# A change to a kernel

A Trainium2 kernel in Tile for eight cores. Each change is traced through the code before it is run; then its result is given, and at the end why.

## The reference

~~~python
import math
import jax, jax.numpy as jnp
from jax import lax
import numpy as np
D_MODEL = 1024
BATCH = 1
SEQ = 2048
DEPTH = 1
D_PLE = 256
A_HEADS = 4
A_DK = 128
A_DV = 128
A_WIDTH = A_HEADS * A_DK
B_HEADS = 8
B_DH = 64
B_WIDTH = B_HEADS * B_DH
D_MIX = A_WIDTH + B_WIDTH
IN_WIDTHS = (A_WIDTH, A_WIDTH, A_HEADS * A_DV, A_HEADS * A_DV,
             B_WIDTH, B_WIDTH, B_WIDTH, B_WIDTH)
D_IN = sum(IN_WIDTHS)
CHUNK = 64
Q_BLOCK = 128
EPS = 1e-6
kernel_name = "hymba_hgrn2_stickbreaking_trunk"
def rmsnorm(x, g):
    xf = x.astype(jnp.float32)
    y = xf * lax.rsqrt(jnp.mean(xf * xf, axis=-1, keepdims=True) + EPS)
    return (y * g.astype(jnp.float32)).astype(x.dtype)
def head_rmsnorm(o, g):
    B_, S_, H, d = o.shape
    y = o * lax.rsqrt(jnp.mean(o * o, axis=-1, keepdims=True) + EPS)
    return y.reshape(B_, S_, H * d) * g.astype(jnp.float32)
def hgrn2_chunkwise(q, k, v, log_f):
    B_, S_, H, dk = q.shape
    dv = v.shape[-1]
    n = S_ // CHUNK
    def to_chunks(t):
        return t.reshape(B_, n, CHUNK, H, t.shape[-1]).transpose(1, 0, 3, 2, 4)
    causal = jnp.tril(jnp.ones((CHUNK, CHUNK), dtype=bool))[:, :, None]
    def step(state, inp):
        qc, kc, vc, gc = inp
        b = jnp.cumsum(gc, axis=2)
        diff = b[:, :, :, None, :] - b[:, :, None, :, :]
        decay = jnp.where(causal, jnp.exp(jnp.where(causal, diff, 0.0)), 0.0)
        scores = jnp.einsum('bhtk,bhtsk,bhsk->bhts', qc, decay, kc)
        o = (jnp.einsum('bhts,bhsv->bhtv', scores, vc)
             + jnp.einsum('bhtk,bhkv->bhtv', qc * jnp.exp(b), state))
        b_last = b[:, :, -1:, :]
        state = (jnp.exp(b_last[:, :, 0, :, None]) * state
                 + jnp.einsum('bhsk,bhsv->bhkv', kc * jnp.exp(b_last - b), vc))
        return state, o
    s0 = jnp.zeros((B_, H, dk, dv), jnp.float32)
    _, o = lax.scan(step, s0, (to_chunks(q), to_chunks(k), to_chunks(v), to_chunks(log_f)))
    return o.transpose(1, 0, 3, 2, 4).reshape(B_, S_, H, dv)
def stick_breaking(q, k, v):
    S_ = q.shape[2]
    scale = B_DH ** -0.5
    outs = []
    for blk in range(S_ // Q_BLOCK):
        t0 = blk * Q_BLOCK
        t1 = t0 + Q_BLOCK
        z = jnp.einsum('bhtd,bhsd->bhts', q[:, :, t0:t1], k[:, :, :t1]) * scale
        mask = jnp.arange(t1)[None, :] < (t0 + jnp.arange(Q_BLOCK))[:, None]
        log_1m = jnp.where(mask, -jax.nn.softplus(z), 0.0)
        log_rest = lax.cumsum(log_1m, axis=3, reverse=True) - log_1m
        w = jnp.where(mask, jnp.exp(jax.nn.log_sigmoid(z) + log_rest), 0.0)
        outs.append(jnp.einsum('bhts,bhsd->bhtd', w, v[:, :, :t1]))
    return jnp.concatenate(outs, axis=2)
def mixer_layer(h, norm_g, w_in, a_norm_g, b_norm_g, w_out, lb):
    B_, S_, _ = h.shape
    f32 = jnp.float32
    u = rmsnorm(h, norm_g)
    proj = jnp.einsum('bsd,de->bse', u, w_in)
    a_q, a_f, a_i, a_g, b_q, b_k, b_v, b_g = jnp.split(
        proj, [int(c) for c in np.cumsum(IN_WIDTHS)[:-1]], axis=-1)
    lb = lb.astype(f32)
    k_a = (1.0 - lb) * jax.nn.sigmoid(-a_f.astype(f32))
    log_f = jnp.log1p(-k_a)
    q_a = jax.nn.silu(a_q.astype(f32))
    hd = lambda t, d: t.reshape(B_, S_, A_HEADS, d)
    o_a = hgrn2_chunkwise(hd(q_a, A_DK), hd(k_a, A_DK), hd(a_i.astype(f32), A_DV), hd(log_f, A_DK))
    o_a = head_rmsnorm(o_a, a_norm_g) * jax.nn.silu(a_g.astype(f32))
    to_heads = lambda t: t.astype(f32).reshape(B_, S_, B_HEADS, B_DH).transpose(0, 2, 1, 3)
    o_b = stick_breaking(to_heads(b_q), to_heads(b_k), to_heads(b_v)).transpose(0, 2, 1, 3)
    o_b = head_rmsnorm(o_b, b_norm_g) * jax.nn.silu(b_g.astype(f32))
    y = jnp.concatenate([o_a, o_b], axis=-1).astype(h.dtype)
    return h + jnp.einsum('bse,ed->bsd', y, w_out)
def setup_float32(seed: int = 0) -> dict:
    key = jax.random.key(0)
    ks = jax.random.split(key, 14)
    f32 = jnp.float32
    nrm = lambda k, shape, s: jax.random.normal(k, shape, f32) * s
    return {
        "x": nrm(ks[0], (BATCH, SEQ, D_MODEL), 1.0),
        "p": nrm(ks[1], (DEPTH, BATCH, SEQ, D_PLE), 1.0),
        "norm_mix": 1.0 + nrm(ks[2], (DEPTH, D_MODEL), 0.02),
        "w_in": nrm(ks[3], (DEPTH, D_MODEL, D_IN), D_MODEL ** -0.5),
        "a_out_norm": 1.0 + nrm(ks[4], (DEPTH, A_HEADS * A_DV), 0.02),
        "b_out_norm": 1.0 + nrm(ks[5], (DEPTH, B_WIDTH), 0.02),
        "w_out": nrm(ks[6], (DEPTH, D_MIX, D_MODEL), 0.5 * D_MIX ** -0.5),
        "lb_logits": nrm(ks[7], (DEPTH, A_WIDTH), 0.1),
        "ple_gate_norm": 1.0 + nrm(ks[8], (DEPTH, D_MODEL), 0.02),
        "w_ple_gate": nrm(ks[9], (DEPTH, D_MODEL, D_MODEL), D_MODEL ** -0.5),
        "w_ple_proj": nrm(ks[10], (DEPTH, D_PLE, D_MODEL), D_PLE ** -0.5),
        "ple_post_norm": 1.0 + nrm(ks[11], (DEPTH, D_MODEL), 0.02),
        "final_norm": 1.0 + nrm(ks[12], (D_MODEL,), 0.02),
    }
def reference_float32(x, p, norm_mix, w_in, a_out_norm, b_out_norm, w_out, lb_logits,
              ple_gate_norm, w_ple_gate, w_ple_proj, ple_post_norm, final_norm):
    sm = jax.nn.softmax(lb_logits.astype(jnp.float32), axis=0)
    lower_bounds = jnp.cumsum(sm, axis=0) - sm[0:1]
    h = x
    for i in range(DEPTH):
        h = mixer_layer(h, norm_mix[i], w_in[i], a_out_norm[i], b_out_norm[i], w_out[i], lower_bounds[i])
        pe = rmsnorm(jnp.einsum('bsc,cd->bsd', p[i], w_ple_proj[i]), ple_post_norm[i])
        gate = jax.nn.sigmoid(jnp.einsum('bsd,de->bse', rmsnorm(h, ple_gate_norm[i]), w_ple_gate[i]))
        h = h + gate * pe
    return rmsnorm(h, final_norm)
_first_inputs = setup_float32
def setup_float32(seed=0):
    import zlib
    import numpy as np
    out = dict(_first_inputs(seed))
    spreads = {}
    factors = {}
    for name, (base, spread) in spreads.items():
        noise = np.random.default_rng([zlib.crc32(name.encode()), seed]).standard_normal(out[name].shape)
        drawn = base * np.exp(spread * noise) if base else spread * noise
        out[name] = __import__('jax').numpy.asarray(drawn.astype(out[name].dtype))
    for name, factor in factors.items():
        out[name] = (out[name] * factor).astype(out[name].dtype)
    return out
_narrow_inputs = setup_float32
def setup_float32(seed=0):
    out = dict(_narrow_inputs(seed))
    wider = {'norm_mix': 7.94,
     'a_out_norm': 12.0,
     'b_out_norm': 12.0,
     'ple_gate_norm': 12.0,
     'ple_post_norm': 6.91,
     'final_norm': 3.25}
    for name, times in wider.items():
        mean = out[name].mean()
        out[name] = (mean + times * (out[name] - mean)).astype(out[name].dtype)
    return out
_drawn_inputs = setup_float32
def setup_float32(seed=0):
    import zlib
    import numpy as np
    out = dict(_drawn_inputs(seed))
    spreads = {}
    factors = {}
    for name, (base, spread) in spreads.items():
        noise = np.random.default_rng([zlib.crc32(name.encode()), seed]).standard_normal(out[name].shape)
        drawn = base * np.exp(spread * noise) if base else spread * noise
        out[name] = __import__('jax').numpy.asarray(drawn.astype(out[name].dtype))
    for name, factor in factors.items():
        out[name] = (out[name] * factor).astype(out[name].dtype)
    return out
def setup_inputs():
    return {k: jnp.asarray(v).astype(jnp.bfloat16) for k, v in setup_float32(0).items()}
def reference(**inputs):
    out = reference_float32(**{k: v.astype(jnp.float32) for k, v in inputs.items()})
    return jax.tree.map(lambda v: v.astype(jnp.bfloat16), out)
~~~

## The kernel

This version passes the check below.

~~~python
import ml_dtypes
import numpy as np
import concourse.bass as bass
import concourse.tile as tile
from concourse import mybir
F32 = mybir.dt.float32
BF = mybir.dt.bfloat16
I32 = mybir.dt.int32
U8 = mybir.dt.uint8
ACT = mybir.ActivationFunctionType
ALU = mybir.AluOpType
AX = mybir.AxisListType
PSUM = bass.MemoryType.PSUM
RG = [list(range(8))]
EPS = 1e-6
def input_shard_spec():
    return {}
def _tables():
    p = np.arange(128)[:, None]
    ident = (p == np.arange(128)[None, :]).astype(np.float32)
    neg = np.where(np.arange(128)[None, :] >= p, -1e30, 0.0).astype(np.float32)
    masks = []
    for l in range(7):
        b = 1 << l
        m = np.arange(64 // b)[:, None] * (2 * b) + np.zeros((1, b), int)
        m = m.reshape(1, 64)
        masks.append(((p >= m) & (p < m + b)).astype(np.uint8))
    return np.concatenate([ident, neg], axis=1).astype(ml_dtypes.bfloat16), np.concatenate(masks, axis=1)
def kernel(tc, ins, outs):
    nc = tc.nc
    V, S, G, PE = nc.vector, nc.scalar, nc.gpsimd, nc.tensor
    pid = nc.partition_id()
    half = pid % 2
    head = pid // 2
    tab_np, mask_np = _tables()
    table = nc.inline_tensor(tab_np, name="ktab")
    mtable = nc.inline_tensor(mask_np, name="kmask")
    flags = nc.inline_tensor(
        np.repeat((np.arange(8) % 2).astype(np.float32)[:, None], 128, axis=1), name="kflag"
    )
    with (
        tc.tile_pool(name="cst", bufs=1) as cst,
        tc.tile_pool(name="bp", bufs=2) as bp,
        tc.tile_pool(name="sm", bufs=4) as sm,
        tc.tile_pool(name="pz", bufs=3, space=PSUM) as pz,
        tc.tile_pool(name="pt", bufs=2, space=PSUM) as ptp,
        tc.tile_pool(name="pm", bufs=2, space=PSUM) as pm,
        tc.tile_pool(name="po", bufs=1, space=PSUM) as po,
    ):
        early_cm = tc.tile_pool(name="early", bufs=1)
        early = early_cm.__enter__()
        wk = early
        xr = cst.tile([128, 2, 1024], BF, name="xr")
        nc.sync.dma_start(out=xr[:, 0, :], in_=ins["x"][0, bass.ds(pid * 128, 128), :])
        nc.sync.dma_start(out=xr[:, 1, :], in_=ins["x"][0, bass.ds(pid * 128 + 1024, 128), :])
        tabs = cst.tile([128, 256], BF, name="tabs")
        nc.scalar.dma_start(out=tabs[:], in_=table[:])
        ident = tabs[:, 0:128]
        negm = tabs[:, 128:256]
        gk = cst.tile([128, 24], BF, name="gk")
        nc.scalar.dma_start(out=gk[:, 16:24], in_=ins["norm_mix"][0, :].rearrange("(k p) -> p k", p=128))
        wB = early.tile([128, 8, 4, 64], BF, name="wB")
        for s in range(4):
            nc.sync.dma_start(
                out=wB[:, :, s, :],
                in_=ins["w_in"][0, :, bass.ds(pid * 64 + (2048 + 512 * s), 64)].rearrange("(k p) n -> p k n", p=128),
            )
        zero = cst.tile([128, 1], F32, name="zero")
        V.memset(zero[:], 0.0)
        def rsqrt(ssq, scale, n):
            m = sm.tile([128, n], F32, name="rs_m")
            V.tensor_scalar(out=m[:], in0=ssq, scalar1=0.5 * scale, scalar2=0.5 * EPS, op0=ALU.mult, op1=ALU.add)
            yi = sm.tile([128, n], I32, name="rs_y")
            V.tensor_scalar(out=yi[:], in0=m[:].bitcast(I32), scalar1=-0.5, scalar2=float(0x5EF759DF), op0=ALU.mult, op1=ALU.add)
            y = yi[:].bitcast(F32)
            t = sm.tile([128, n], F32, name="rs_t")
            for _ in range(2):
                if n == 1:
                    V.scalar_tensor_tensor(out=t[:], in0=y, scalar=y, in1=m[:], op0=ALU.mult, op1=ALU.mult)
                else:
                    V.tensor_tensor(out=t[:], in0=y, in1=y, op=ALU.mult)
                    V.tensor_tensor(out=t[:], in0=t[:], in1=m[:], op=ALU.mult)
                V.scalar_tensor_tensor(out=y, in0=t[:], scalar=-1.5, in1=y, op0=ALU.add, op1=ALU.mult)
            return yi
        uT = cst.tile([128, 2, 8, 8, 128], BF, name="uT")
        uTm = early.tile([128, 2, 8, 128], BF, name="uTm")
        junk = cst.tile([128, 1024], BF, name="junk")
        for hf in range(2):
            ssq = sm.tile([128, 1], F32, name="ssq")
            S.activation(junk[:], xr[:, hf, :], ACT.Square, accum_out=ssq[:])
            rs = rsqrt(ssq[:], 1.0 / 1024, 1)
            u = wk.tile([128, 1024], BF, name="u")
            V.tensor_scalar(out=u[:], in0=xr[:, hf, :], scalar1=rs[:].bitcast(F32), scalar2=None, op0=ALU.mult)
            pt = pm.tile([128, 8, 128], BF, name="ps")
            for k in range(8):
                PE.transpose(pt[:, k, :], u[:, k * 128:(k + 1) * 128], ident)
            V.tensor_tensor(out=uTm[:, hf], in0=pt[:], in1=gk[:, 16:24].unsqueeze(2).to_broadcast([128, 8, 128]), op=ALU.mult)
            with tc.collective(replica_groups=RG, shared_outs=[uT[:, hf]], sems=1, stream=f"u{hf}") as cc:
                (recv,) = cc.sems
                cc.remote_dma_broadcast_einops(uT[:, hf], uTm[:, hf], remote_sem=recv, repeat="R p k t -> S p R k t")
                cc.wait_inc(recv, 16, acquire=[uT[:, hf]])
        wA = early.tile([128, 8, 4, 128], BF, name="wA")
        for s in range(4):
            V.tensor_copy(wA[:, 0, s, 0:1], uTm[:, 1, 0, 0:1])
            nc.sync.dma_start(
                out=wA[:, :, s, :],
                in_=ins["w_in"][0, :, bass.ds(head * 128 + 512 * s, 128)].rearrange("(k p) n -> p k n", p=128),
            )
        flag = cst.tile([128, 1], F32, name="flag")
        nc.sync.dma_start(out=flag[:], in_=flags[bass.ds(pid, 1), :].rearrange("a p -> p a"))
        mask = cst.tile([128, 7, 64], U8, name="mask")
        nc.sync.dma_start(out=mask[:].rearrange("p a b -> p (a b)"), in_=mtable[:])
        nc.sync.dma_start(out=gk[:, 0:4], in_=ins["a_out_norm"][0, :].rearrange("(k p) -> p k", p=128))
        nc.sync.dma_start(out=gk[:, 4:8], in_=ins["b_out_norm"][0, :].rearrange("(k p) -> p k", p=128))
        nc.sync.dma_start(out=gk[:, 8:16], in_=ins["ple_gate_norm"][0, :].rearrange("(k p) -> p k", p=128))
        qT = cst.tile([64, 2048], BF, name="qT")
        kT = cst.tile([64, 2048], BF, name="kT")
        vB = cst.tile([128, 16, 64], BF, name="vB")
        gB = cst.tile([128, 16, 64], BF, name="gB")
        def proj_b(hf):
            for g in range(2):
                ps = pm.tile([128, 512], F32, name="ps")
                for k in range(8):
                    PE.matmul(
                        ps[:].rearrange("p (r t) -> p r t", r=4),
                        lhsT=wB[:, k, 0:2, :].rearrange("p a b -> p (a b)"),
                        rhs=uT[:, hf, 4 * g:4 * g + 4, k, :],
                        start=(k == 0), stop=(k == 7),
                    )
                c0 = hf * 1024 + g * 512
                V.tensor_copy(qT[:, c0:c0 + 512], ps[0:64, :])
                S.copy(kT[:, c0:c0 + 512], ps[64:128, :])
            for g in range(2):
                ps = pm.tile([128, 4, 2, 64], F32, name="ps")
                for r in range(4):
                    for k in range(8):
                        PE.matmul(
                            ps[:, r].rearrange("p a b -> p (a b)"),
                            lhsT=uT[:, hf, 4 * g + r, k, :],
                            rhs=wB[:, k, 2:4, :].rearrange("p a b -> p (a b)"),
                            start=(k == 0), stop=(k == 7),
                        )
                i0 = hf * 8 + g * 4
                V.tensor_copy(vB[:, i0:i0 + 4, :], ps[:, :, 0, :])
                sg = wk.tile([128, 4, 64], BF, name="sgB")
                S.activation(sg[:], ps[:, :, 1, :], ACT.Sigmoid)
                V.tensor_tensor(out=gB[:, i0:i0 + 4, :], in0=ps[:, :, 1, :], in1=sg[:], op=ALU.mult)
        def fold():
            for k in range(8):
                S.activation(wo[:, k, :], wo[:, k, :], ACT.Copy, scale=gkf[:, k:k + 1])
            for k in range(8):
                S.activation(wg[:, k, :], wg[:, k, :], ACT.Copy, scale=gkf[:, 8 + k:9 + k])
        pe = cst.tile([128, 2, 1024], BF, name="pe")
        def pe_rows():
            for hf in range(2):
                pt = pm.tile([128, 2, 128], BF, name="ps")
                for k in range(2):
                    PE.transpose(pt[:, k, :], pr[:, hf, k * 128:(k + 1) * 128], ident)
                pT = wk.tile([128, 2, 128], BF, name="pT")
                V.tensor_copy(pT[:], pt[:])
                pes = wk.tile([128, 1024], F32, name="pes")
                ssq = sm.tile([128, 2], F32, name="ssq2")
                for n in range(2):
                    sl = slice(n * 512, n * 512 + 512)
                    ps = pm.tile([128, 512], F32, name="ps")
                    for k in range(2):
                        PE.matmul(ps[:], lhsT=pT[:, k, :], rhs=wp[:, k, sl], start=(k == 0), stop=(k == 1))
                    S.copy(pes[:, sl], ps[:])
                    S.activation(junk[:, 0:512], pes[:, sl], ACT.Square, accum_out=ssq[:, n:n + 1])
                V.tensor_tensor(out=ssq[:, 0:1], in0=ssq[:, 0:1], in1=ssq[:, 1:2], op=ALU.add)
                rs = rsqrt(ssq[:, 0:1], 1.0 / 1024, 1)
                V.scalar_tensor_tensor(out=pe[:, hf, :], in0=pes[:], scalar=rs[:].bitcast(F32), in1=gpost[:], op0=ALU.mult, op1=ALU.mult)
        NC = 4
        Cb = [bp.tile([128, 2049], F32, name=f"C{a}", bufs=1) for a in range(NC)]
        for a in range(NC):
            V.memset(Cb[a][:, 2048:2049], 1.0)
        yB = [cst.tile([128, 8, 64], BF, name=f"yB{a}") for a in range(2)]
        yBr = [cst.tile([128, 8, 64], BF, name=f"yBr{a}") for a in range(2)]
        def b_tile(i, cnt, o_ps):
            n = 128 * (i + 1)
            C = Cb[cnt % NC]
            base = 2048 - n
            for hi in range(n, 0, -512):
                lo = max(hi - 512, 0)
                m = hi - lo
                zc = pz.tile([128, 512], F32, name="z")
                PE.matmul(zc[:, 0:m], lhsT=qT[:, i * 128:(i + 1) * 128], rhs=kT[:, lo:hi], start=True, stop=hi < n)
                if hi == n:
                    PE.matmul(zc[:, m - 128:m], lhsT=ident, rhs=negm, start=False, stop=True)
                S.activation(C[:, base + lo:base + hi], zc[:, 0:m], ACT.Sigmoid, scale=-0.125)
                init = 1.0 if hi == n else C[:, base + hi:base + hi + 1]
                V.tensor_tensor_scan(out=C[:, base + lo:base + hi][:, ::-1], data0=C[:, base + lo:base + hi][:, ::-1],
                                     data1=zero[:].to_broadcast([128, m]), initial=init, op0=ALU.mult, op1=ALU.add)
                w = bp.tile([128, 512], BF, name="w", bufs=4)
                G.tensor_tensor(out=w[:, 0:m], in0=C[:, base + lo + 1:base + hi + 1], in1=C[:, base + lo:base + hi], op=ALU.subtract)
                j0, j1 = lo // 128, hi // 128
                pt = ptp.tile([128, 4, 128], BF, name="pt")
                for j in range(j0, j1):
                    PE.transpose(pt[:, j - j0, :], w[:, (j - j0) * 128:(j - j0 + 1) * 128], ident)
                wT = bp.tile([128, 4, 128], BF, name="wT", bufs=4)
                S.copy(wT[:, 0:j1 - j0, :], pt[:, 0:j1 - j0, :])
                for j in range(j0, j1):
                    PE.matmul(o_ps, lhsT=wT[:, j - j0, :], rhs=vB[:, j, :],
                              start=(hi == n and j == j0), stop=(lo == 0 and j == j1 - 1))
        def b_finish(tiles, st, o4):
            sq = bp.tile([128, 4, 64], F32, name="sqB")
            S.activation(sq[:], o4[:], ACT.Square)
            ssq = sm.tile([128, 4], F32, name="ssq4")
            V.reduce_sum(ssq[:], sq[:], axis=AX.X)
            rs = rsqrt(ssq[:], 1.0 / 64, 4)
            V.tensor_tensor(out=sq[:], in0=o4[:], in1=rs[:].bitcast(F32).unsqueeze(2).to_broadcast([128, 4, 64]), op=ALU.mult)
            i0 = tiles[0]
            V.tensor_tensor(out=yB[st][:, i0 % 8:i0 % 8 + 4, :], in0=sq[:], in1=gB[:, i0:i0 + 4, :], op=ALU.mult)
        def post(st):
            yT = wk.tile([128, 8, 128], BF, name="yT")
            pa = pm.tile([128, 4, 128], BF, name="ps")
            for k in range(4):
                PE.transpose(pa[:, k, :], yAr[:, 2 * k + st, :], ident)
            S.copy(yT[:, 0:4, :], pa[:])
            pb = ptp.tile([128, 4, 128], BF, name="pt")
            for k in range(4):
                PE.transpose(pb[:, k, :], yBr[st][:, 2 * k:2 * k + 2, :].rearrange("p a b -> p (a b)"), ident)
            V.tensor_copy(yT[:, 4:8, :], pb[:])
            h = wk.tile([128, 1024], F32, name="h")
            hb = wk.tile([128, 1024], BF, name="hb")
            hT = wk.tile([128, 8, 128], BF, name="hT")
            ssq = sm.tile([128, 2], F32, name="ssq2")
            ps2 = [pm.tile([128, 512], F32, name="ps") for _ in range(2)]
            for ks in (range(0, 4), range(4, 8)):
                for n in range(2):
                    for k in ks:
                        PE.matmul(ps2[n][:], lhsT=yT[:, k, :], rhs=wo[:, k, n * 512:(n + 1) * 512],
                                  start=(k == 0), stop=(k == 7))
            for n in range(2):
                sl = slice(n * 512, n * 512 + 512)
                V.tensor_tensor(out=h[:, sl], in0=ps2[n][:], in1=xr[:, st, sl], op=ALU.add)
                S.copy(hb[:, sl], h[:, sl])
                pt = ptp.tile([128, 4, 128], BF, name="pt")
                for k in range(4):
                    PE.transpose(pt[:, k, :], hb[:, (4 * n + k) * 128:(4 * n + k + 1) * 128], ident)
                V.tensor_copy(hT[:, 4 * n:4 * n + 4, :], pt[:])
                S.activation(junk[:, sl], h[:, sl], ACT.Square, accum_out=ssq[:, n:n + 1])
            V.tensor_tensor(out=ssq[:, 0:1], in0=ssq[:, 0:1], in1=ssq[:, 1:2], op=ALU.add)
            rs = rsqrt(ssq[:, 0:1], 1.0 / 1024, 1)
            gt = wk.tile([128, 1024], BF, name="gt")
            ssq = sm.tile([128, 2], F32, name="ssq2")
            ps2 = [pm.tile([128, 512], F32, name="ps") for _ in range(2)]
            for ks in (range(0, 4), range(4, 8)):
                for n in range(2):
                    for k in ks:
                        PE.matmul(ps2[n][:], lhsT=hT[:, k, :], rhs=wg[:, k, n * 512:(n + 1) * 512],
                                  start=(k == 0), stop=(k == 7))
            for n in range(2):
                sl = slice(n * 512, n * 512 + 512)
                S.activation(gt[:, sl], ps2[n][:], ACT.Sigmoid, scale=rs[:].bitcast(F32))
                V.tensor_tensor(out=gt[:, sl], in0=gt[:, sl], in1=pe[:, st, sl], op=ALU.mult)
                V.tensor_tensor(out=h[:, sl], in0=h[:, sl], in1=gt[:, sl], op=ALU.add)
                S.activation(junk[:, sl], h[:, sl], ACT.Square, accum_out=ssq[:, n:n + 1])
            V.tensor_tensor(out=ssq[:, 0:1], in0=ssq[:, 0:1], in1=ssq[:, 1:2], op=ALU.add)
            rs = rsqrt(ssq[:, 0:1], 1.0 / 1024, 1)
            ob = wk.tile([128, 1024], BF, name="ob")
            V.scalar_tensor_tensor(out=ob[:], in0=h[:], scalar=rs[:].bitcast(F32), in1=gfin[:], op0=ALU.mult, op1=ALU.mult)
            return ob
        def out_rows(st, ob):
            og = uT[:, st].rearrange("p r k t -> p r (k t)")
            with tc.collective(replica_groups=RG, shared_outs=[og], sems=1, stream=f"o{st}") as cc:
                (recv,) = cc.sems
                cc.remote_dma_broadcast_einops(og, ob[:], remote_sem=recv, repeat="R p f -> S p R f")
                cc.wait_inc(recv, 16, acquire=[og])
            nc.sync.dma_start(out=outs[0][0, st * 1024:(st + 1) * 1024, :].rearrange("(r p) d -> p r d", p=128), in_=og)
        def send_yB(st):
            with tc.collective(replica_groups=RG, shared_outs=[yBr[st][:]], sems=1, stream=f"yB{st}") as cc:
                (recv,) = cc.sems
                cc.remote_dma_broadcast_einops(yBr[st][:], yB[st][:], remote_sem=recv, rearrange="R p S f -> S p R f")
                cc.wait_inc(recv, 16, acquire=[yBr[st][:]])
        def group(tiles):
            o4 = po.tile([128, 4, 64], F32, name="o4")
            for i in tiles:
                b_tile(i, cnt[0], o4[:, i % 4, :])
                cnt[0] += 1
                yield
            b_finish(tiles, tiles[0] // 8, o4)
        cnt = [0]
        order = tc.manual_schedule(engines={mybir.EngineType.Pool})
        order.__enter__()
        proj_b(0)
        with tc.high_priority(-100):
            proj_b(1)
        pr = cst.tile([128, 2, 256], BF, name="pr")
        wp = cst.tile([128, 2, 1024], BF, name="wp")
        gpost = cst.tile([128, 1024], BF, name="gpost")
        gfin = cst.tile([128, 1024], BF, name="gfin")
        wo = cst.tile([128, 8, 1024], BF, name="wo")
        wg = cst.tile([128, 8, 1024], BF, name="wg")
        def late_load(dst, src):
            V.tensor_copy(dst[tuple([slice(None)] + [0] * (len(dst.shape) - 2) + [slice(0, 1)])], gB[:, 4, 0:1])
            nc.sync.dma_start(out=dst, in_=src)
        late_load(pr[:, 0, :], ins["p"][0, 0, bass.ds(pid * 128, 128), :])
        late_load(pr[:, 1, :], ins["p"][0, 0, bass.ds(pid * 128 + 1024, 128), :])
        late_load(wp[:], ins["w_ple_proj"][0].rearrange("(k p) n -> p k n", p=128))
        late_load(gpost[:], ins["ple_post_norm"][0, :].partition_broadcast(128))
        for w, src in ((wo, "w_out"), (wg, "w_ple_gate")):
            for k in range(0, 8, 2):
                late_load(w[:, k:k + 2, :], ins[src][0, k * 128:(k + 2) * 128, :].rearrange("(k p) n -> p k n", p=128))
        late_load(gfin[:], ins["final_norm"][:].partition_broadcast(128))
        gkf = cst.tile([128, 16], F32, name="gkf")
        V.tensor_copy(gkf[:], gk[:, 0:16])
        for _ in group([0, 1, 2, 3]):
            pass
        for _ in group([4, 5, 6, 7]):
            pass
        send_yB(0)
        qP = cst.tile([128, 1024], BF, name="qP")
        kX = cst.tile([128, 1024], BF, name="kX")
        q0 = cst.tile([128, 1024], BF, name="q0")
        fT = cst.tile([128, 1024], F32, name="fT")
        vA = cst.tile([128, 8, 128], BF, name="vA")
        gA = cst.tile([128, 8, 128], BF, name="gA")
        for g in range(2):
            sl = slice(g * 512, g * 512 + 512)
            psq = pm.tile([128, 512], F32, name="ps")
            psf = pm.tile([128, 512], F32, name="ps")
            for w, ps in ((0, psq), (1, psf)):
                for k in range(8):
                    PE.matmul(
                        ps[:].rearrange("p (a r t) -> p a r t", a=1, r=4),
                        lhsT=wA[:, k, w, :],
                        rhs=uT[:, bass.ds(half, 1), 4 * g:4 * g + 4, k, :],
                        start=(k == 0), stop=(k == 7),
                    )
            sg = wk.tile([128, 512], BF, name="sgA")
            S.activation(sg[:], psq[:], ACT.Sigmoid)
            V.tensor_tensor(out=q0[:, sl], in0=psq[:], in1=sg[:], op=ALU.mult)
            S.activation(kX[:, sl], psf[:], ACT.Sigmoid, scale=-1.0)
            S.activation(fT[:, sl], psf[:], ACT.Sigmoid)
        for c2 in range(4):
            ps = pm.tile([128, 2, 2, 128], F32, name="ps")
            for r in range(2):
                for k in range(8):
                    PE.matmul(
                        ps[:, r].rearrange("p a b -> p (a b)"),
                        lhsT=uT[:, bass.ds(half, 1), 2 * c2 + r, k, :].rearrange("p a t -> p (a t)"),
                        rhs=wA[:, k, 2:4, :].rearrange("p a b -> p (a b)"),
                        start=(k == 0), stop=(k == 7),
                    )
            cs = slice(2 * c2, 2 * c2 + 2)
            V.tensor_copy(vA[:, cs, :], ps[:, :, 0, :])
            sg = wk.tile([128, 2, 128], BF, name="sgA")
            S.activation(sg[:], ps[:, :, 1, :], ACT.Sigmoid)
            V.tensor_tensor(out=gA[:, cs, :], in0=ps[:, :, 1, :], in1=sg[:], op=ALU.mult)
        early_cm.__exit__(None, None, None)
        late_cm = tc.tile_pool(name="late", bufs=1)
        wk = late_cm.__enter__()
        sc = cst.tile([128, 1024], BF, name="sc")
        for g in range(2):
            ps = pm.tile([128, 4, 128], F32, name="ps")
            for c in range(4):
                cc_ = slice((4 * g + c) * 128, (4 * g + c + 1) * 128)
                PE.matmul(ps[:, c, :], lhsT=kX[:, cc_], rhs=q0[:, cc_], start=True, stop=True)
            V.tensor_tensor(out=sc[:, g * 512:(g + 1) * 512].rearrange("p (c t) -> p c t", c=4), in0=ps[:],
                            in1=ident.unsqueeze(1).to_broadcast([128, 4, 128]), op=ALU.mult)
        V.tensor_tensor(out=qP[:], in0=q0[:], in1=fT[:], op=ALU.mult)
        T = fT
        for l in range(7):
            b = 1 << l
            n = 1024 // (2 * b)
            qv = qP[:].rearrange("p (n two b) -> p n two b", two=2, b=b)
            kv = kX[:].rearrange("p (n two b) -> p n two b", two=2, b=b)
            scv = sc[:].rearrange("p (c m two b) -> p c m two b", c=8, two=2, b=b)
            Tv = T[:].rearrange("p (n two) -> p n two", two=2)
            Tb = cst.tile([128, 2 * n], BF, name=f"Tb{l}")
            S.copy(Tb[:], T[:])
            Tbv = Tb[:].rearrange("p (n two) -> p n two", two=2)
            ps = pm.tile([128, 8, 64], F32, name="ps")
            m = 64 // b
            for c in range(8):
                PE.matmul(ps[:, c, :].rearrange("p (m b) -> p m b", b=b), lhsT=kX[:, c * 128:(c + 1) * 128],
                          rhs=qv[:, c * m:(c + 1) * m, 1, :], start=True, stop=True)
            for c in range(0, 8, 8):
                V.copy_predicated(
                    sc[:].rearrange("p (n two b) -> p n two b", two=2, b=b)[:, :, 1, :],
                    mask[:, l, :].unsqueeze(1).to_broadcast([128, 8, 64]),
                    ps[:].rearrange("p c (m b) -> p (c m) b", b=b),
                )
            V.tensor_tensor(out=qv[:, :, 1, :], in0=qv[:, :, 1, :], in1=Tbv[:, :, 0:1].to_broadcast([128, n, b]), op=ALU.mult)
            V.tensor_tensor(out=kv[:, :, 0, :], in0=kv[:, :, 0, :], in1=Tbv[:, :, 1:2].to_broadcast([128, n, b]), op=ALU.mult)
            Tn = cst.tile([128, n], F32, name=f"T{l}")
            V.tensor_tensor(out=Tn[:], in0=Tv[:, :, 0], in1=Tv[:, :, 1], op=ALU.mult)
            T = Tn
        kN = cst.tile([128, 8, 128], BF, name="kN")
        pt = pm.tile([128, 8, 128], BF, name="ps")
        for c in range(8):
            PE.transpose(pt[:, c, :], kX[:, c * 128:(c + 1) * 128], ident)
        S.copy(kN[:], pt[:])
        dS = [pm.tile([128, 4, 128], F32, name="ps") for _ in range(2)]
        for c in range(8):
            PE.matmul(dS[c // 4][:, c % 4, :], lhsT=kN[:, c, :], rhs=vA[:, c, :], start=True, stop=True)
        St = cst.tile([128, 9, 128], F32, name="St")
        D = cst.tile([128, 8], F32, name="D")
        V.memset(St[:, 0, :], 0.0)
        V.memset(D[:, 0:1], 1.0)
        for c in range(8):
            V.scalar_tensor_tensor(out=St[:, c + 1, :], in0=St[:, c, :], scalar=T[:, c:c + 1], in1=dS[c // 4][:, c % 4, :], op0=ALU.mult, op1=ALU.add)
            if c < 7:
                V.tensor_tensor(out=D[:, c + 1:c + 2], in0=D[:, c:c + 1], in1=T[:, c:c + 1], op=ALU.mult)
        Sl = cst.tile([128, 128], BF, name="Sl")
        V.tensor_copy(Sl[:], St[:, 8, :])
        Sall = cst.tile([128, 8, 128], BF, name="Sall")
        hi = group([12, 13, 14, 15])
        next(hi)
        next(hi)
        with tc.collective(replica_groups=RG, shared_outs=[Sall[:]], sems=1, stream=f"S") as cc:
            (recv,) = cc.sems
            cc.remote_dma_broadcast_einops(Sall[:], Sl[:], remote_sem=recv, repeat="R p f -> S p R f")
            cc.wait_inc(recv, 16, acquire=[Sall[:]])
        S0 = cst.tile([128, 128], F32, name="S0")
        V.tensor_scalar(out=S0[:], in0=Sall[:, bass.ds(head * 2, 1), :].rearrange("p a f -> p (a f)"), scalar1=flag[:], scalar2=None, op0=ALU.mult)
        Sb = cst.tile([128, 8, 128], BF, name="Sb")
        for c in range(8):
            V.scalar_tensor_tensor(out=Sb[:, c, :], in0=S0[:], scalar=D[:, c:c + 1], in1=St[:, c, :], op0=ALU.mult, op1=ALU.add)
        yA = cst.tile([128, 8, 128], BF, name="yA")
        for g in range(2):
            ps = pm.tile([128, 4, 128], F32, name="ps")
            for c in range(4):
                cc_ = slice((4 * g + c) * 128, (4 * g + c + 1) * 128)
                PE.matmul(ps[:, c, :], lhsT=sc[:, cc_], rhs=vA[:, 4 * g + c, :], start=True, stop=False)
                PE.matmul(ps[:, c, :], lhsT=qP[:, cc_], rhs=Sb[:, 4 * g + c, :], start=False, stop=True)
            sq = wk.tile([128, 4, 128], F32, name="sqA")
            S.activation(sq[:], ps[:], ACT.Square)
            ssq = sm.tile([128, 4], F32, name="ssq4")
            V.reduce_sum(ssq[:], sq[:], axis=AX.X)
            rs = rsqrt(ssq[:], 1.0 / 128, 4)
            V.tensor_tensor(out=sq[:], in0=ps[:], in1=rs[:].bitcast(F32).unsqueeze(2).to_broadcast([128, 4, 128]), op=ALU.mult)
            V.tensor_tensor(out=yA[:, 4 * g:4 * g + 4, :], in0=sq[:], in1=gA[:, 4 * g:4 * g + 4, :], op=ALU.mult)
        yAr = cst.tile([128, 8, 128], BF, name="yAr")
        next(hi)
        with tc.collective(replica_groups=RG, shared_outs=[yAr[:]], sems=1, stream=f"yA") as cc:
            (recv,) = cc.sems
            cc.remote_dma_broadcast_einops(yAr[:], yA[:], remote_sem=recv, rearrange="R p S f -> S p R f")
            cc.wait_inc(recv, 16, acquire=[yAr[:]])
        with tc.high_priority(-600):
            fold()
            pe_rows()
        next(hi)
        next(hi, None)
        ob = post(0)
        for _ in group([8, 9, 10, 11]):
            pass
        send_yB(1)
        out_rows(0, ob)
        out_rows(1, post(1))
        order.__exit__(None, None, None)
        late_cm.__exit__(None, None, None)
~~~

## The check

Each version is built for the chip and then run in the instruction-level simulator with its race detector on. The run must end, and the outputs must be finite and agree with the reference within bounds. A version can fail by a data race, a semaphore race, a deadlock, NaN or inf, wrong values, a read of memory that it has not written, or a refusal by the build. The simulator fills memory that was never written with NaN and refuses most reads of bytes that still belong to an earlier tile. Tile gives a tile its slot at its first write; tiles of one tag take their slots in the order in which the code first writes them, while other ready work may be reordered; a deadlock over slots is found when the kernel is built.

## Change 1, to the kernel above

~~~diff
--- before.py
+++ after.py
@@ -1,3 +1,4 @@
+import itertools
 import ml_dtypes
 import numpy as np
 import concourse.bass as bass
@@ -19,13 +20,13 @@
     p = np.arange(128)[:, None]
     ident = (p == np.arange(128)[None, :]).astype(np.float32)
     neg = np.where(np.arange(128)[None, :] >= p, -1e30, 0.0).astype(np.float32)
+    eye = (p % 64 == np.arange(64)[None, :]).astype(np.float32)
     masks = []
-    for l in range(7):
+    for l in range(6):
         b = 1 << l
-        m = np.arange(64 // b)[:, None] * (2 * b) + np.zeros((1, b), int)
-        m = m.reshape(1, 64)
-        masks.append(((p >= m) & (p < m + b)).astype(np.uint8))
-    return np.concatenate([ident, neg], axis=1).astype(ml_dtypes.bfloat16), np.concatenate(masks, axis=1)
+        m = (np.arange(32 // b)[:, None] * (2 * b) + np.zeros((1, b), int)).reshape(1, 32)
+        masks.append(((p % 64 >= m) & (p % 64 < m + b)).astype(np.uint8))
+    return np.concatenate([ident, neg, eye], axis=1).astype(ml_dtypes.bfloat16), np.concatenate(masks, axis=1)
 def kernel(tc, ins, outs):
     nc = tc.nc
     V, S, G, PE = nc.vector, nc.scalar, nc.gpsimd, nc.tensor
@@ -53,10 +54,11 @@
         xr = cst.tile([128, 2, 1024], BF, name="xr")
         nc.sync.dma_start(out=xr[:, 0, :], in_=ins["x"][0, bass.ds(pid * 128, 128), :])
         nc.sync.dma_start(out=xr[:, 1, :], in_=ins["x"][0, bass.ds(pid * 128 + 1024, 128), :])
-        tabs = cst.tile([128, 256], BF, name="tabs")
+        tabs = cst.tile([128, 320], BF, name="tabs")
         nc.scalar.dma_start(out=tabs[:], in_=table[:])
         ident = tabs[:, 0:128]
         negm = tabs[:, 128:256]
+        eye = tabs[:, 256:320]
         gk = cst.tile([128, 24], BF, name="gk")
         nc.scalar.dma_start(out=gk[:, 16:24], in_=ins["norm_mix"][0, :].rearrange("(k p) -> p k", p=128))
         wB = early.tile([128, 8, 4, 64], BF, name="wB")
@@ -65,8 +67,20 @@
                 out=wB[:, :, s, :],
                 in_=ins["w_in"][0, :, bass.ds(pid * 64 + (2048 + 512 * s), 64)].rearrange("(k p) n -> p k n", p=128),
             )
+        wo = cst.tile([128, 8, 1024], BF, name="wo")
+        wg = cst.tile([128, 8, 1024], BF, name="wg")
+        uTm = wo[:, 0:2, :].rearrange("p a (k t) -> p a k t", k=8)
+        wp = wg[:, 0:2, :]
+        gpost = wg[:, 2, :]
+        pr = wg[:, 3, 0:512].rearrange("p (a c) -> p a c", a=2)
+        nc.sync.dma_start(out=pr[:, 0, :], in_=ins["p"][0, 0, bass.ds(pid * 128, 128), :])
+        nc.sync.dma_start(out=pr[:, 1, :], in_=ins["p"][0, 0, bass.ds(pid * 128 + 1024, 128), :])
+        nc.sync.dma_start(out=wp, in_=ins["w_ple_proj"][0].rearrange("(k p) n -> p k n", p=128))
+        nc.sync.dma_start(out=gpost, in_=ins["ple_post_norm"][0, :].partition_broadcast(128))
+        warm = cst.tile([128, 1], F32, name="warm")
         zero = cst.tile([128, 1], F32, name="zero")
         V.memset(zero[:], 0.0)
+        S.activation(warm[:], zero[:], ACT.Sigmoid)
         def rsqrt(ssq, scale, n):
             m = sm.tile([128, n], F32, name="rs_m")
             V.tensor_scalar(out=m[:], in0=ssq, scalar1=0.5 * scale, scalar2=0.5 * EPS, op0=ALU.mult, op1=ALU.add)
@@ -83,7 +97,6 @@
                 V.scalar_tensor_tensor(out=y, in0=t[:], scalar=-1.5, in1=y, op0=ALU.add, op1=ALU.mult)
             return yi
         uT = cst.tile([128, 2, 8, 8, 128], BF, name="uT")
-        uTm = early.tile([128, 2, 8, 128], BF, name="uTm")
         junk = cst.tile([128, 1024], BF, name="junk")
         for hf in range(2):
             ssq = sm.tile([128, 1], F32, name="ssq")
@@ -108,11 +121,12 @@
             )
         flag = cst.tile([128, 1], F32, name="flag")
         nc.sync.dma_start(out=flag[:], in_=flags[bass.ds(pid, 1), :].rearrange("a p -> p a"))
-        mask = cst.tile([128, 7, 64], U8, name="mask")
+        mask = cst.tile([128, 6, 32], U8, name="mask")
+        V.memset(mask[:, 0, 0:1], 0)
         nc.sync.dma_start(out=mask[:].rearrange("p a b -> p (a b)"), in_=mtable[:])
-        nc.sync.dma_start(out=gk[:, 0:4], in_=ins["a_out_norm"][0, :].rearrange("(k p) -> p k", p=128))
-        nc.sync.dma_start(out=gk[:, 4:8], in_=ins["b_out_norm"][0, :].rearrange("(k p) -> p k", p=128))
-        nc.sync.dma_start(out=gk[:, 8:16], in_=ins["ple_gate_norm"][0, :].rearrange("(k p) -> p k", p=128))
+        for k, src in ((0, "a_out_norm"), (4, "b_out_norm"), (8, "ple_gate_norm")):
+            n = 8 if k == 8 else 4
+            nc.sync.dma_start(out=gk[:, k:k + n], in_=ins[src][0, :].rearrange("(k p) -> p k", p=128))
         qT = cst.tile([64, 2048], BF, name="qT")
         kT = cst.tile([64, 2048], BF, name="kT")
         vB = cst.tile([128, 16, 64], BF, name="vB")
@@ -158,18 +172,18 @@
                     PE.transpose(pt[:, k, :], pr[:, hf, k * 128:(k + 1) * 128], ident)
                 pT = wk.tile([128, 2, 128], BF, name="pT")
                 V.tensor_copy(pT[:], pt[:])
-                pes = wk.tile([128, 1024], F32, name="pes")
                 ssq = sm.tile([128, 2], F32, name="ssq2")
+                ps2 = [pm.tile([128, 512], F32, name="ps") for _ in range(2)]
                 for n in range(2):
                     sl = slice(n * 512, n * 512 + 512)
-                    ps = pm.tile([128, 512], F32, name="ps")
                     for k in range(2):
-                        PE.matmul(ps[:], lhsT=pT[:, k, :], rhs=wp[:, k, sl], start=(k == 0), stop=(k == 1))
-                    S.copy(pes[:, sl], ps[:])
-                    S.activation(junk[:, 0:512], pes[:, sl], ACT.Square, accum_out=ssq[:, n:n + 1])
+                        PE.matmul(ps2[n][:], lhsT=pT[:, k, :], rhs=wp[:, k, sl], start=(k == 0), stop=(k == 1))
+                    S.activation(junk[:, 0:512], ps2[n][:], ACT.Square, accum_out=ssq[:, n:n + 1])
                 V.tensor_tensor(out=ssq[:, 0:1], in0=ssq[:, 0:1], in1=ssq[:, 1:2], op=ALU.add)
                 rs = rsqrt(ssq[:, 0:1], 1.0 / 1024, 1)
-                V.scalar_tensor_tensor(out=pe[:, hf, :], in0=pes[:], scalar=rs[:].bitcast(F32), in1=gpost[:], op0=ALU.mult, op1=ALU.mult)
+                for n in range(2):
+                    sl = slice(n * 512, n * 512 + 512)
+                    V.scalar_tensor_tensor(out=pe[:, hf, sl], in0=ps2[n][:], scalar=rs[:].bitcast(F32), in1=gpost[:, sl], op0=ALU.mult, op1=ALU.mult)
         NC = 4
         Cb = [bp.tile([128, 2049], F32, name=f"C{a}", bufs=1) for a in range(NC)]
         for a in range(NC):
@@ -202,6 +216,7 @@
                 for j in range(j0, j1):
                     PE.matmul(o_ps, lhsT=wT[:, j - j0, :], rhs=vB[:, j, :],
                               start=(hi == n and j == j0), stop=(lo == 0 and j == j1 - 1))
+                yield
         def b_finish(tiles, st, o4):
             sq = bp.tile([128, 4, 64], F32, name="sqB")
             S.activation(sq[:], o4[:], ACT.Square)
@@ -276,40 +291,36 @@
         def group(tiles):
             o4 = po.tile([128, 4, 64], F32, name="o4")
             for i in tiles:
-                b_tile(i, cnt[0], o4[:, i % 4, :])
+                yield from b_tile(i, cnt[0], o4[:, i % 4, :])
                 cnt[0] += 1
-                yield
             b_finish(tiles, tiles[0] // 8, o4)
+        def adv(gen, n=99):
+            for _ in range(n):
+                if next(gen, "end") == "end":
+                    break
         cnt = [0]
         order = tc.manual_schedule(engines={mybir.EngineType.Pool})
         order.__enter__()
         proj_b(0)
         with tc.high_priority(-100):
             proj_b(1)
-        pr = cst.tile([128, 2, 256], BF, name="pr")
-        wp = cst.tile([128, 2, 1024], BF, name="wp")
-        gpost = cst.tile([128, 1024], BF, name="gpost")
         gfin = cst.tile([128, 1024], BF, name="gfin")
-        wo = cst.tile([128, 8, 1024], BF, name="wo")
-        wg = cst.tile([128, 8, 1024], BF, name="wg")
         def late_load(dst, src):
             V.tensor_copy(dst[tuple([slice(None)] + [0] * (len(dst.shape) - 2) + [slice(0, 1)])], gB[:, 4, 0:1])
             nc.sync.dma_start(out=dst, in_=src)
-        late_load(pr[:, 0, :], ins["p"][0, 0, bass.ds(pid * 128, 128), :])
-        late_load(pr[:, 1, :], ins["p"][0, 0, bass.ds(pid * 128 + 1024, 128), :])
-        late_load(wp[:], ins["w_ple_proj"][0].rearrange("(k p) n -> p k n", p=128))
-        late_load(gpost[:], ins["ple_post_norm"][0, :].partition_broadcast(128))
         for w, src in ((wo, "w_out"), (wg, "w_ple_gate")):
             for k in range(0, 8, 2):
                 late_load(w[:, k:k + 2, :], ins[src][0, k * 128:(k + 2) * 128, :].rearrange("(k p) n -> p k n", p=128))
         late_load(gfin[:], ins["final_norm"][:].partition_broadcast(128))
         gkf = cst.tile([128, 16], F32, name="gkf")
         V.tensor_copy(gkf[:], gk[:, 0:16])
-        for _ in group([0, 1, 2, 3]):
-            pass
-        for _ in group([4, 5, 6, 7]):
-            pass
+        pe_rows()
+        adv(group([0, 1, 2, 3]))
+        adv(group([4, 5, 6, 7]))
+        hi = itertools.chain(group([12, 13, 14, 15]), group([8, 9, 10, 11]))
+        adv(hi, 4)
         send_yB(0)
+        adv(hi, 2)
         qP = cst.tile([128, 1024], BF, name="qP")
         kX = cst.tile([128, 1024], BF, name="kX")
         q0 = cst.tile([128, 1024], BF, name="q0")
@@ -351,42 +362,59 @@
         early_cm.__exit__(None, None, None)
         late_cm = tc.tile_pool(name="late", bufs=1)
         wk = late_cm.__enter__()
-        sc = cst.tile([128, 1024], BF, name="sc")
+        sd = cst.tile([128, 8, 64], BF, name="sd")
+        sc = cst.tile([128, 8, 128], BF, name="sc")
+        V.memset(sc[64:128, :, 0:64], 0.0)
         for g in range(2):
-            ps = pm.tile([128, 4, 128], F32, name="ps")
+            ps = pm.tile([128, 4, 64], F32, name="ps")
             for c in range(4):
-                cc_ = slice((4 * g + c) * 128, (4 * g + c + 1) * 128)
-                PE.matmul(ps[:, c, :], lhsT=kX[:, cc_], rhs=q0[:, cc_], start=True, stop=True)
-            V.tensor_tensor(out=sc[:, g * 512:(g + 1) * 512].rearrange("p (c t) -> p c t", c=4), in0=ps[:],
-                            in1=ident.unsqueeze(1).to_broadcast([128, 4, 128]), op=ALU.mult)
-        V.tensor_tensor(out=qP[:], in0=q0[:], in1=fT[:], op=ALU.mult)
+                for i in range(2):
+                    blk = slice((4 * g + c) * 128 + 64 * i, (4 * g + c) * 128 + 64 * i + 64)
+                    PE.matmul(ps[64 * i:64 * i + 64, c, :], lhsT=kX[:, blk], rhs=q0[:, blk], start=True, stop=True)
+            V.tensor_tensor(out=sd[:, 4 * g:4 * g + 4, :], in0=ps[:], in1=eye.unsqueeze(1).to_broadcast([128, 4, 64]), op=ALU.mult)
+            V.tensor_tensor(out=qP[:, g * 512:(g + 1) * 512], in0=q0[:, g * 512:(g + 1) * 512], in1=fT[:, g * 512:(g + 1) * 512], op=ALU.mult)
         T = fT
         for l in range(7):
             b = 1 << l
             n = 1024 // (2 * b)
             qv = qP[:].rearrange("p (n two b) -> p n two b", two=2, b=b)
             kv = kX[:].rearrange("p (n two b) -> p n two b", two=2, b=b)
-            scv = sc[:].rearrange("p (c m two b) -> p c m two b", c=8, two=2, b=b)
             Tv = T[:].rearrange("p (n two) -> p n two", two=2)
             Tb = cst.tile([128, 2 * n], BF, name=f"Tb{l}")
             S.copy(Tb[:], T[:])
             Tbv = Tb[:].rearrange("p (n two) -> p n two", two=2)
-            ps = pm.tile([128, 8, 64], F32, name="ps")
-            m = 64 // b
-            for c in range(8):
-                PE.matmul(ps[:, c, :].rearrange("p (m b) -> p m b", b=b), lhsT=kX[:, c * 128:(c + 1) * 128],
-                          rhs=qv[:, c * m:(c + 1) * m, 1, :], start=True, stop=True)
-            for c in range(0, 8, 8):
+            if l < 6:
+                m = 32 // b
+                ps = pm.tile([128, 8, 32], F32, name="ps")
+            else:
+                ps = pm.tile([64, 8, 64], F32, name="ps")
+            for g in range(2):
+                for c in range(4 * g, 4 * g + 4):
+                    if l == 6:
+                        PE.matmul(ps[:, c, :], lhsT=kX[:, c * 128:c * 128 + 64], rhs=qP[:, c * 128 + 64:c * 128 + 128], start=True, stop=True)
+                        continue
+                    for i in range(2):
+                        PE.matmul(ps[64 * i:64 * i + 64, c, :].rearrange("p (m b) -> p m b", b=b),
+                                  lhsT=kX[:, c * 128 + 64 * i:c * 128 + 64 * i + 64],
+                                  rhs=qv[:, (2 * c + i) * m:(2 * c + i + 1) * m, 1, :], start=True, stop=True)
+                ns = slice(g * n // 2, (g + 1) * n // 2)
+                V.tensor_tensor(out=qv[:, ns, 1, :], in0=qv[:, ns, 1, :], in1=Tbv[:, ns, 0:1].to_broadcast([128, n // 2, b]), op=ALU.mult)
+                G.tensor_tensor(out=kv[:, ns, 0, :], in0=kv[:, ns, 0, :], in1=Tbv[:, ns, 1:2].to_broadcast([128, n // 2, b]), op=ALU.mult)
+            if l < 6:
                 V.copy_predicated(
-                    sc[:].rearrange("p (n two b) -> p n two b", two=2, b=b)[:, :, 1, :],
-                    mask[:, l, :].unsqueeze(1).to_broadcast([128, 8, 64]),
+                    sd[:].rearrange("p c (m two b) -> p (c m) two b", two=2, b=b)[:, :, 1, :],
+                    mask[:, l, :].unsqueeze(1).to_broadcast([128, 8, 32]),
                     ps[:].rearrange("p c (m b) -> p (c m) b", b=b),
                 )
-            V.tensor_tensor(out=qv[:, :, 1, :], in0=qv[:, :, 1, :], in1=Tbv[:, :, 0:1].to_broadcast([128, n, b]), op=ALU.mult)
-            V.tensor_tensor(out=kv[:, :, 0, :], in0=kv[:, :, 0, :], in1=Tbv[:, :, 1:2].to_broadcast([128, n, b]), op=ALU.mult)
+            else:
+                S.copy(sc[0:64, :, 64:128], ps[:])
             Tn = cst.tile([128, n], F32, name=f"T{l}")
             V.tensor_tensor(out=Tn[:], in0=Tv[:, :, 0], in1=Tv[:, :, 1], op=ALU.mult)
             T = Tn
+            adv(hi, 1)
+            if l == 5:
+                for i in range(2):
+                    S.copy(sc[64 * i:64 * i + 64, :, 64 * i:64 * i + 64], sd[64 * i:64 * i + 64])
         kN = cst.tile([128, 8, 128], BF, name="kN")
         pt = pm.tile([128, 8, 128], BF, name="ps")
         for c in range(8):
@@ -406,46 +434,45 @@
         Sl = cst.tile([128, 128], BF, name="Sl")
         V.tensor_copy(Sl[:], St[:, 8, :])
         Sall = cst.tile([128, 8, 128], BF, name="Sall")
-        hi = group([12, 13, 14, 15])
-        next(hi)
-        next(hi)
-        with tc.collective(replica_groups=RG, shared_outs=[Sall[:]], sems=1, stream=f"S") as cc:
+        adv(hi, 3)
+        with tc.collective(replica_groups=RG, shared_outs=[Sall[:]], sems=1, stream="S") as cc:
             (recv,) = cc.sems
             cc.remote_dma_broadcast_einops(Sall[:], Sl[:], remote_sem=recv, repeat="R p f -> S p R f")
             cc.wait_inc(recv, 16, acquire=[Sall[:]])
-        S0 = cst.tile([128, 128], F32, name="S0")
+        adv(hi, 4)
+        Sb = cst.tile([128, 8, 128], BF, name="Sb")
+        S.copy(Sb[:], St[:, 0:8, :])
+        qD = cst.tile([128, 8, 128], BF, name="qD")
+        for c in range(8):
+            S.activation(qD[:, c, :], qP[:, c * 128:(c + 1) * 128], ACT.Copy, scale=D[:, c:c + 1])
+        S0 = cst.tile([128, 128], BF, name="S0")
         V.tensor_scalar(out=S0[:], in0=Sall[:, bass.ds(head * 2, 1), :].rearrange("p a f -> p (a f)"), scalar1=flag[:], scalar2=None, op0=ALU.mult)
-        Sb = cst.tile([128, 8, 128], BF, name="Sb")
-        for c in range(8):
-            V.scalar_tensor_tensor(out=Sb[:, c, :], in0=S0[:], scalar=D[:, c:c + 1], in1=St[:, c, :], op0=ALU.mult, op1=ALU.add)
         yA = cst.tile([128, 8, 128], BF, name="yA")
         for g in range(2):
             ps = pm.tile([128, 4, 128], F32, name="ps")
-            for c in range(4):
-                cc_ = slice((4 * g + c) * 128, (4 * g + c + 1) * 128)
-                PE.matmul(ps[:, c, :], lhsT=sc[:, cc_], rhs=vA[:, 4 * g + c, :], start=True, stop=False)
-                PE.matmul(ps[:, c, :], lhsT=qP[:, cc_], rhs=Sb[:, 4 * g + c, :], start=False, stop=True)
-            sq = wk.tile([128, 4, 128], F32, name="sqA")
-            S.activation(sq[:], ps[:], ACT.Square)
+            for j in range(4):
+                c = 4 * g + j
+                PE.matmul(ps[:, j, :], lhsT=sc[:, c, :], rhs=vA[:, c, :], start=True, stop=False)
+                PE.matmul(ps[:, j, :], lhsT=qP[:, c * 128:(c + 1) * 128], rhs=Sb[:, c, :], start=False, stop=False)
+                PE.matmul(ps[:, j, :], lhsT=qD[:, c, :], rhs=S0[:], start=False, stop=True)
             ssq = sm.tile([128, 4], F32, name="ssq4")
-            V.reduce_sum(ssq[:], sq[:], axis=AX.X)
+            for j in range(4):
+                S.activation(junk[:, 0:128], ps[:, j, :], ACT.Square, accum_out=ssq[:, j:j + 1])
             rs = rsqrt(ssq[:], 1.0 / 128, 4)
-            V.tensor_tensor(out=sq[:], in0=ps[:], in1=rs[:].bitcast(F32).unsqueeze(2).to_broadcast([128, 4, 128]), op=ALU.mult)
-            V.tensor_tensor(out=yA[:, 4 * g:4 * g + 4, :], in0=sq[:], in1=gA[:, 4 * g:4 * g + 4, :], op=ALU.mult)
+            yb = wk.tile([128, 4, 128], BF, name="yb")
+            for j in range(4):
+                S.activation(yb[:, j, :], ps[:, j, :], ACT.Copy, scale=rs[:, j:j + 1].bitcast(F32))
+            V.tensor_tensor(out=yA[:, 4 * g:4 * g + 4, :], in0=yb[:], in1=gA[:, 4 * g:4 * g + 4, :], op=ALU.mult)
         yAr = cst.tile([128, 8, 128], BF, name="yAr")
-        next(hi)
-        with tc.collective(replica_groups=RG, shared_outs=[yAr[:]], sems=1, stream=f"yA") as cc:
+        adv(hi, 4)
+        with tc.collective(replica_groups=RG, shared_outs=[yAr[:]], sems=1, stream="yA") as cc:
             (recv,) = cc.sems
             cc.remote_dma_broadcast_einops(yAr[:], yA[:], remote_sem=recv, rearrange="R p S f -> S p R f")
             cc.wait_inc(recv, 16, acquire=[yAr[:]])
         with tc.high_priority(-600):
             fold()
-            pe_rows()
-        next(hi)
-        next(hi, None)
         ob = post(0)
-        for _ in group([8, 9, 10, 11]):
-            pass
+        adv(hi)
         send_yB(1)
         out_rows(0, ob)
         out_rows(1, post(1))
~~~

### Trace

1. The diff in order:
- `_tables`: `eye` adds 64 columns, so `tabs` has 320; the masks become 6 levels of 32 columns.
- `wo` and `wg` move to the front of the kernel. `uTm` becomes a view of `wo[:, 0:2, :]`. `wp`, `gpost` and `pr` become views of `wg[:, 0:2, :]`, `wg[:, 2, :]` and `wg[:, 3, 0:512]`, loaded by four early DMAs.
- `warm` gets one Sigmoid. `mask` shrinks and gets a memset. The `gk` loads become a loop.
- `pe_rows` drops `pes` and holds two `ps` slots.
- `b_tile` yields per 512-column piece; `adv` drives the generators; `hi` chains two groups.
- The late loads of `pr`, `wp` and `gpost` go away. `pe_rows()` moves behind the late loads.
- `sd` and `sc` are rebuilt from 64-wide blocks; GpSimd takes the `kv` update.
- `qD`, bf16 `S0`, three matmuls per chunk, and ScalarE squares and scales in the `yA` part.

2. Tables. `ident, neg, eye` is 128+128+64 = 320 columns, and `eye = tabs[:, 256:320]`. Masks: 6·32 = 192 columns, which `mask[128, 6, 32]` flattens to. At l=0, m is 0,2,…,62, and `p % 64` serves both halves; at l=5, m is 0..31. These counts agree.

3. `uTm` in `wo`. Two rows of 1024 split as k=8, t=128 give [128, 2, 8, 128]. It is written by the `uTm[:, hf]` multiply and read by the broadcasts and by `V.tensor_copy(wA[:, 0, s, 0:1], uTm[:, 1, 0, 0:1])`. Does the load of `w_out` into `wo[:, 0:2]` come too early? It is traced after those readers on the same tile, so the write-after-read is tracked. Nothing reads `uTm` later, so the alias is consumed before it is replaced.

4. The `wg` views. Early writers: `pr[:, 0, :]` and `pr[:, 1, :]` fill bytes of `wg[:, 3, 0:512]`, `wp` fills `wg[:, 0:2]`, and `gpost` fills `wg[:, 2]`. Question: does `pe_rows` read them before the gate weights replace them?

The loop `for w, src in ((wo, "w_out"), (wg, "w_ple_gate"))` runs k = 0, 2, 4, 6. For `wg`, k=0 executes `late_load(w[:, 0:2, :], ins["w_ple_gate"][0, 0:256, :]...)`, over all of `wp`. k=2 writes `wg[:, 2:4, :]` from rows 256:512, over all of `gpost` and `pr`.

After the loop come `late_load(gfin[:], ...)`, the `gkf` copy, and only then `pe_rows()`. Nothing calls `pe_rows` earlier; the old call in the `high_priority(-600)` block is deleted.

5. Could scheduling rescue that order? Dependencies are tracked from the traced accesses. In the trace the order on these bytes is early DMA, marker copy plus gate DMA, then the reads in `pe_rows`. The reads therefore depend on the gate DMA and wait for it. No schedule can deliver the early contents, and no race arises because the order is enforced.

6. The values that result. `PE.transpose(pt[:, k, :], pr[:, hf, ...])` transposes elements of `w_ple_gate`, standard deviation 1/32. `wp[:, k, sl]` is also `w_ple_gate`. A 256-term product sum has magnitude about 16/1024 = 0.016, so its mean square is about 2.4e-4, well above EPS, and the rsqrt stays finite. The output is multiplied by `gpost[:, sl]`, which now holds gate weights of about 0.03 in place of a norm gain near 1.

So `pe` is about 0.03 in size and unrelated to `p`; the reference has values about 1. `post` adds `gt * pe` to `h`, with gates around 0.5: a contribution of roughly that size is absent from an `h` of order 1, on every row. The final norm cannot hide it. Everything stays finite and written.

7. Would a build refusal come first? PSUM remains 3+2+2+1 = 8 banks. `ps` at [128, 8, 32] F32 is 1 KiB and [64, 8, 64] F32 is 2 KiB, within one bank. In `pe_rows`, `pt` and `ps2[0]` take the two slots; `ps2[1]` follows when `V.tensor_copy(pT[:], pt[:])` has read `pt`. The next trip's `pt` waits for `ps2[0]`'s final multiply, which does not depend on it. No slot cycle. SBUF falls: `pr`, `wp`, `gpost`, `uTm` and `pes` go, while `sd`, `qD` and `yb` are small.

8. Half-width levels. At l=0, m=32, n=512; the rhs rows `(2*c + i)*m` for c=0, i=1 are 32:64, tokens 64..127. At l=5, m=1 and row 2c+i is the 64-block. At l=6, n=8, `ns` is 0:4 and 4:8, and the plain slices pair keys 0..63 with queries 64..127, all causal, so no mask is needed. Output starts at partitions 0 and 64 are legal column positions. The update of half g=0 touches chunks 0..3 only, while the g=1 matmuls read 4..7. `copy_predicated` merges c (stride 64) with m (32/b steps of 2b = 64) exactly.

9. GpSimd's new operands `kv` and `Tbv` lie in SBUF; the Trainium skill's PSUM page bars that engine from PSUM, and these two do not touch it. `sc`'s lower-left block is written by `V.memset(sc[64:128, :, 0:64], 0.0)`, its diagonal blocks at l==5 and its upper-right at l==6: all bytes are covered before the matmul reads.

10. Generators. Tiles 12–15 give 4 pieces each (16 yields) and tiles 8–11 give 3 each (12). Advances: 4+2+7+3 = 16, then 4 enter the second group after `b_finish` has read the single `o4`, then 4, then the rest. `send_yB(1)` follows `adv(hi)`, so both halves of `yB[1]` are written.

11. State term. `Sb` holds local states, `qD` is `qP` times `D`, and the third matmul adds `qD` against `S0`; this equals the old `S0*D + St`. One accumulation chain per column range, closed before the next begins.

12. Weighing: the one fault found is certain on every schedule. `pe_rows()` is traced after `w_ple_gate` has overwritten `wp`, `gpost` and `pr`. The accesses are ordered, in bounds and finite, so the forecast is a run that completes and then misses the reference.

Verdict before the run: it gives wrong values (chance of passing: 3 in 100).

### Result

The version gave wrong values.

~~~text
AssertionError: relative error 4.778865e-01 > 2e-2
assert 0.47788654796875835 < 0.02
~~~

## Trying a fix

Steps 4 to 6 found this fault. The relative error 4.778865e-01 against 2e-2 comes from `pe` built out of `w_ple_gate` bytes. The reads in `pe_rows()` must be traced after the early DMAs and before the two `wg` late loads, k=0 and k=2.

~~~diff
--- before.py
+++ after.py
@@ -309,4 +309,5 @@
             V.tensor_copy(dst[tuple([slice(None)] + [0] * (len(dst.shape) - 2) + [slice(0, 1)])], gB[:, 4, 0:1])
             nc.sync.dma_start(out=dst, in_=src)
+        pe_rows()
         for w, src in ((wo, "w_out"), (wg, "w_ple_gate")):
             for k in range(0, 8, 2):
@@ -315,5 +316,4 @@
         gkf = cst.tile([128, 16], F32, name="gkf")
         V.tensor_copy(gkf[:], gk[:, 0:16])
-        pe_rows()
         adv(group([0, 1, 2, 3]))
         adv(group([4, 5, 6, 7]))
~~~

`pe_rows()` now reads `pr`, `wp` and `gpost` with only their early loads before it, and the marker copies and gate loads wait for those reads. The `ps` order is unchanged, both `proj_b` calls still precede it, `wk` is still `early`, and no tile is added. No wait leads back from `pe_rows()` to a late load. The remaining risk is rounding in the new bf16 `S0`, `qD` and `yb`, or a slip hidden under the large error. Chance of passing: 92 in 100.

The patched version passed the check.

The pass confirms the placement: with `pe_rows()` traced before the `late_load` loop the outputs agree with the reference in the simulator; the patched version was not run on a chip. It does not test the bf16 steps separately. The patch cures the fault and keeps the views. The first two `wg` loads now wait for the reads in `pe_rows()`, which sharing the bytes requires. Any point after `pe_rows` is defined and before that loop would also put the reads first.

## Why change 1 failed

The rule is Tile's: dependencies follow the traced order of accesses to shared bytes. A read traced after two writes waits for the later one and sees its contents, so the program is ordered, initialised and finite.

Before the change, `pr`, `wp` and `gpost` were separate tiles that the weight loads never touched, so even a later `pe_rows()` was safe. A chip running the failing program would compute the same wrong term (not run).

The trace in hindsight. Steps 4 to 6 decided it, and they hold: the overwrite precedes the reads in the trace, a race is excluded, and the size estimate points to a plain miss of the reference. The yield counts of step 10 (16 and 12) and the 192 mask columns of step 2 recount correctly.

One detail of step 2 is false: at l=5 the code gives `m` = 0 in all 32 columns, and it is the admitted keys `p % 64` that run from 0 to 31. The mask itself is right, so the forecast does not change.

The trace named no second fault. The patched version keeps the `uTm` view of `wo`, the half-width levels, the generator advances and the state term of steps 3, 8, 10 and 11, so its pass supports those together, for the simulator.

To carry over. When separate tiles become views of a weight buffer that is reloaded later, check that every reader of the view is traced before the reload. Dependency tracking enforces the traced order, so a reader traced after it gets the new contents without any race report.
